# Expert-weight prefetch on the sync queue: how slot-free waits are placed around the w1/w3 and w2 loads of each expert pair

A Trainium2 kernel in raw Bass, reviewed for correctness before it was run.

## The reference

~~~python
import math
import jax, jax.numpy as jnp
from jax import lax
import numpy as np
D_MODEL = 1024
BATCH = 1
SEQ = 256
DEPTH = 1
CHUNK = 64
D_MIX = D_MODEL
D_SSM = D_MIX // 2
SSM_GROUP = 16
N_SSM_GROUPS = D_SSM // SSM_GROUP
SSM_STATE = 64
D_ATT = D_MIX - D_SSM
HEAD_DIM = 64
N_HEADS = D_ATT // HEAD_DIM
Q_BLOCK = 128
N_EXPERTS = 64
TOP_K = 8
N_EXPERT_GROUPS = 8
TOPK_GROUPS = 4
D_EXPERT = 256
D_SHARED = 256
ROUTED_SCALE = 2.5
TOKEN_BLOCK = 128
EPS = 1e-6
DT_MIN = 1e-3
DT_MAX = 1e-1
LAMBDA_RE_MAX = -1e-4
kernel_name = "hymba_s5_stickbreak_moe_block"
def rms_norm(x, g):
    xf = x.astype(jnp.float32)
    y = xf * lax.rsqrt(jnp.mean(xf * xf, axis=-1, keepdims=True) + EPS)
    return (y * g.astype(jnp.float32)).astype(x.dtype)
def s5_mixer(u, lam_re, lam_im, b_re, b_im, c_re, c_im, d_skip, log_step, w_glu, b_glu):
    f32 = jnp.float32
    bsz, seq, _ = u.shape
    uf = u.astype(f32)
    lam = lax.complex(jnp.minimum(lam_re.astype(f32), LAMBDA_RE_MAX), lam_im.astype(f32))
    step = jnp.exp(log_step.astype(f32))[:, None]
    lam_bar = jnp.exp(lam * step)
    b_mat = lax.complex(b_re.astype(f32), b_im.astype(f32))
    b_bar = ((lam_bar - 1.0) / lam)[..., None] * b_mat
    c_mat = lax.complex(c_re.astype(f32), c_im.astype(f32))
    n_chunks = seq // CHUNK
    u_c = uf.reshape(bsz, n_chunks, CHUNK, N_SSM_GROUPS, SSM_GROUP).transpose(1, 2, 0, 3, 4)
    a_chunk = jnp.broadcast_to(lam_bar, (CHUNK, bsz, N_SSM_GROUPS, SSM_STATE))
    def combine(left, right):
        a_l, b_l = left
        a_r, b_r = right
        return a_r * a_l, a_r * b_l + b_r
    def chunk_step(h0, u_blk):
        bu = jnp.einsum('cbgh,gph->cbgp', u_blk.astype(jnp.complex64), b_bar)
        bu = bu.at[0].add(lam_bar * h0)
        _, states = lax.associative_scan(combine, (a_chunk, bu), axis=0)
        y = jnp.einsum('cbgp,ghp->cbgh', states, c_mat).real
        return states[-1], y
    h0 = jnp.zeros((bsz, N_SSM_GROUPS, SSM_STATE), jnp.complex64)
    _, y = lax.scan(chunk_step, h0, u_c)
    y = y.transpose(2, 0, 1, 3, 4).reshape(bsz, seq, D_SSM)
    y = jax.nn.gelu(y + d_skip.astype(f32) * uf)
    y = y * jax.nn.sigmoid(y @ w_glu.astype(f32) + b_glu.astype(f32))
    return y.astype(u.dtype)
def stick_breaking_attention(q, k, v):
    f32 = jnp.float32
    bsz, seq, _, _ = q.shape
    qh = q.astype(f32).transpose(0, 2, 1, 3)
    kh = k.astype(f32).transpose(0, 2, 1, 3)
    vh = v.astype(f32).transpose(0, 2, 1, 3)
    scale = 1.0 / math.sqrt(HEAD_DIM)
    outs = []
    for blk in range(seq // Q_BLOCK):
        start = blk * Q_BLOCK
        end = start + Q_BLOCK
        qb = qh[:, :, start:end]
        kp = kh[:, :, :end]
        vp = vh[:, :, :end]
        z = jnp.einsum('bhqd,bhkd->bhqk', qb, kp) * scale
        t_pos = start + jnp.arange(Q_BLOCK)[:, None]
        s_pos = jnp.arange(end)[None, :]
        mask = s_pos < t_pos
        log_1m = jnp.where(mask, jax.nn.log_sigmoid(-z), 0.0)
        after = lax.cumsum(log_1m, axis=3, reverse=True) - log_1m
        w = jnp.where(mask, jnp.exp(jax.nn.log_sigmoid(z) + after), 0.0)
        outs.append(jnp.einsum('bhqk,bhkd->bhqd', w, vp))
    o = jnp.concatenate(outs, axis=2)
    return o.transpose(0, 2, 1, 3).reshape(bsz, seq, D_ATT)
def swiglu(h, w1, w3, w2):
    return (jax.nn.silu(h @ w1) * (h @ w3)) @ w2
def moe_ffn(h, w_router, router_bias, e_w1, e_w3, e_w2, s_w1, s_w3, s_w2):
    f32 = jnp.float32
    bsz, seq, d = h.shape
    ht = h.reshape(-1, d)
    n_tok = ht.shape[0]
    scores = jax.nn.sigmoid((ht @ w_router).astype(f32))
    biased = scores + router_bias.astype(f32)
    grp = biased.reshape(n_tok, N_EXPERT_GROUPS, N_EXPERTS // N_EXPERT_GROUPS)
    grp_score = jnp.sum(lax.top_k(grp, 2)[0], axis=-1)
    _, grp_idx = lax.top_k(grp_score, TOPK_GROUPS)
    grp_mask = jnp.sum(jax.nn.one_hot(grp_idx, N_EXPERT_GROUPS, dtype=f32), axis=1)
    expert_mask = jnp.repeat(grp_mask, N_EXPERTS // N_EXPERT_GROUPS, axis=1)
    sel = jnp.where(expert_mask > 0, biased, -jnp.inf)
    _, idx = lax.top_k(sel, TOP_K)
    w = jnp.take_along_axis(scores, idx, axis=1)
    w = w / jnp.sum(w, axis=-1, keepdims=True) * ROUTED_SCALE
    gate = jnp.sum(jax.nn.one_hot(idx, N_EXPERTS, dtype=f32) * w[..., None], axis=1)
    def expert_block(args):
        xb, gb = args
        a = jnp.einsum('td,edf->tef', xb, e_w1)
        b = jnp.einsum('td,edf->tef', xb, e_w3)
        act = jax.nn.silu(a) * b * gb.astype(xb.dtype)[..., None]
        return jnp.einsum('tef,efd->td', act, e_w2)
    routed = lax.map(expert_block, (ht.reshape(-1, TOKEN_BLOCK, d),
                                    gate.reshape(-1, TOKEN_BLOCK, N_EXPERTS)))
    routed = routed.reshape(n_tok, d)
    shared = swiglu(ht, s_w1, s_w3, s_w2)
    return (routed + shared).reshape(bsz, seq, d)
def setup_inputs(seed: int = 0) -> dict:
    key = jax.random.key(seed)
    ks = jax.random.split(key, 32)
    f32 = jnp.float32
    L, G, P, H = DEPTH, N_SSM_GROUPS, SSM_STATE, SSM_GROUP
    nrm = lambda k, shape, s: jax.random.normal(k, shape, f32) * s
    gain = lambda k, shape: 1.0 + 0.01 * jax.random.normal(k, shape, f32)
    d_in = D_SSM + 3 * D_ATT
    return {
        "x": jax.random.normal(ks[0], (BATCH, SEQ, D_MODEL), f32),
        "g_mix": gain(ks[1], (L, D_MODEL)),
        "w_in": nrm(ks[2], (L, D_MODEL, d_in), D_MODEL ** -0.5),
        "lam_re": -0.5 + 0.01 * jax.random.normal(ks[3], (L, G, P), f32),
        "lam_im": jnp.pi * jnp.arange(P, dtype=f32)[None, None, :]
                  + 0.01 * jax.random.normal(ks[4], (L, G, P), f32),
        "b_re": nrm(ks[5], (L, G, P, H), (2.0 * H) ** -0.5),
        "b_im": nrm(ks[6], (L, G, P, H), (2.0 * H) ** -0.5),
        "c_re": nrm(ks[7], (L, G, H, P), (2.0 * P) ** -0.5),
        "c_im": nrm(ks[8], (L, G, H, P), (2.0 * P) ** -0.5),
        "d_skip": jax.random.normal(ks[9], (L, D_SSM), f32),
        "log_step": jax.random.uniform(ks[10], (L, G), f32, math.log(DT_MIN), math.log(DT_MAX)),
        "w_glu": nrm(ks[11], (L, D_SSM, D_SSM), D_SSM ** -0.5),
        "b_glu": nrm(ks[12], (L, D_SSM), 0.01),
        "g_q": gain(ks[13], (L, HEAD_DIM)),
        "g_k": gain(ks[14], (L, HEAD_DIM)),
        "g_out_ssm": gain(ks[15], (L, D_SSM)),
        "g_out_att": gain(ks[16], (L, D_ATT)),
        "w_out": nrm(ks[17], (L, D_MIX, D_MODEL), D_MIX ** -0.5),
        "g_ffn": gain(ks[18], (L, D_MODEL)),
        "w_router": nrm(ks[19], (L, D_MODEL, N_EXPERTS), D_MODEL ** -0.5),
        "router_bias": nrm(ks[20], (L, N_EXPERTS), 0.01),
        "e_w1": nrm(ks[21], (L, N_EXPERTS, D_MODEL, D_EXPERT), D_MODEL ** -0.5),
        "e_w3": nrm(ks[22], (L, N_EXPERTS, D_MODEL, D_EXPERT), D_MODEL ** -0.5),
        "e_w2": nrm(ks[23], (L, N_EXPERTS, D_EXPERT, D_MODEL), D_EXPERT ** -0.5),
        "s_w1": nrm(ks[24], (L, D_MODEL, D_SHARED), D_MODEL ** -0.5),
        "s_w3": nrm(ks[25], (L, D_MODEL, D_SHARED), D_MODEL ** -0.5),
        "s_w2": nrm(ks[26], (L, D_SHARED, D_MODEL), D_SHARED ** -0.5),
    }
def reference(x, g_mix, w_in, lam_re, lam_im, b_re, b_im, c_re, c_im, d_skip, log_step,
              w_glu, b_glu, g_q, g_k, g_out_ssm, g_out_att, w_out, g_ffn, w_router,
              router_bias, e_w1, e_w3, e_w2, s_w1, s_w3, s_w2):
    bsz, seq, _ = x.shape
    h = x
    for l in range(DEPTH):
        hn = rms_norm(h, g_mix[l])
        proj = hn @ w_in[l]
        u, q, k, v = jnp.split(proj, [D_SSM, D_SSM + D_ATT, D_SSM + 2 * D_ATT], axis=-1)
        y_ssm = s5_mixer(u, lam_re[l], lam_im[l], b_re[l], b_im[l], c_re[l], c_im[l],
                         d_skip[l], log_step[l], w_glu[l], b_glu[l])
        q = rms_norm(q.reshape(bsz, seq, N_HEADS, HEAD_DIM), g_q[l])
        k = rms_norm(k.reshape(bsz, seq, N_HEADS, HEAD_DIM), g_k[l])
        v = v.reshape(bsz, seq, N_HEADS, HEAD_DIM)
        y_att = stick_breaking_attention(q, k, v).astype(h.dtype)
        mixed = jnp.concatenate([rms_norm(y_ssm, g_out_ssm[l]),
                                 rms_norm(y_att, g_out_att[l])], axis=-1)
        h = h + mixed @ w_out[l]
        h = h + moe_ffn(rms_norm(h, g_ffn[l]), w_router[l], router_bias[l], e_w1[l],
                        e_w3[l], e_w2[l], s_w1[l], s_w3[l], s_w2[l])
    return h
_drawn_inputs = setup_inputs
def setup_inputs(seed=0):
    import zlib
    import numpy as np
    out = dict(_drawn_inputs(seed))
    spreads = {}
    factors = {}
    for name, (base, spread) in spreads.items():
        noise = np.random.default_rng([zlib.crc32(name.encode()), seed]).standard_normal(out[name].shape)
        drawn = base * np.exp(spread * noise) if base else spread * noise
        out[name] = __import__('jax').numpy.asarray(drawn.astype(out[name].dtype))
    for name, factor in factors.items():
        out[name] = (out[name] * factor).astype(out[name].dtype)
    return out
~~~

## The kernel before

This version deadlocked:

~~~text
DeadlockException: Deadlock detected!
simulate(): machine quiescent with 10 timeline(s) still parked — deadlock:
  core 0 I-1192: parked on SemWait { wait: SyncWait { sync_type: semaphore, id: 229, ant_name: Some("w13_in0"), wait_mode: sem_ge_reg, wait_value: None, wait_reg: Some("PE_tmp_1189") }, receive_overhead_ns: 12 }
  core 0 I-1833: parked on SemWait { wait: SyncWait { sync_type: semaphore, id: 218, ant_name: Some("up_done"), wait_mode: sem_ge_reg, wait_value: None, wait_reg: Some("Activation_tmp_1830") }, receive_overhead_ns: 8 }
  core 0 I-1835: parked on DeviceAcquire { device: Engine { engine: Activation, component: WAIT_STAGE }, role: OTHER, parts: DeviceParts { mask: 65535, mode: 0 } }
  core 0 I-1837: parked on DeviceAcquire { device: Engine { engine: Activation, component: WAIT_STAGE }, role: OTHER, parts: DeviceParts { mask: 65535, mode: 0 } }
  core 0 I-1839: parked on DeviceAcquire { device: Engine { engine: Activation, component: WAIT_STAGE }, role: OTHER, parts: DeviceParts { mask: 65535, mode: 0 } }
  core 0 I-2687: parked on SemWait { wait: SyncWait { sync_type: semaphore, id: 219, ant_name: Some("silu_done"), wait_mode: sem_ge_reg, wait_value: None, wait_reg: Some("DVE_tmp_2684") }, receive_overhead_ns: 7 }
  core 0 I-2689: parked on DeviceAcquire { device: Engine { engine: DVE, component: WAIT_STAGE }, role: OTHER, parts: DeviceParts { mask: 65535, mode: 0 } }
[cut]
~~~

Parts that the change does not touch are left out, as marked.

~~~python
from contextlib import ExitStack
import numpy as np
import concourse.bass as bass
from concourse import mybir
FP32 = mybir.dt.float32
BF16 = mybir.dt.bfloat16
I32 = mybir.dt.int32
ALU = mybir.AluOpType
ACT = mybir.ActivationFunctionType
AX = mybir.AxisListType
D = 1024
T = 256
DS = 512
KT = D // 128
G, P, H = 32, 64, 16
PR = G // 2
L = 8
C = T // L
NH, DH = 8, 64
E, TOPK, NG, GE, TOPG = 64, 8, 8, 8, 4
F = 256
SLOTS = 64
EB = 8
NB = E // EB
NPAIR = EB // 2
EPS = 1e-6
ROUTED_SCALE = 2.5
BIG = 3.0e38
TWO_PI = 2 * np.pi
PI_DOWN = 3.1415925
ROUND_MAGIC = 12582912.0
RSQRT_MAGIC = 1597463007.0
# ... lines 33 to 40 left out
def build(nc, I, out):
    ctx = ExitStack()
    with ctx:
        def sb(name, words, dt=FP32, parts=128):
            return ctx.enter_context(nc.sbuf_tensor(name, [parts, words], dt))
        def sem(name):
            return ctx.enter_context(nc.semaphore(name))
        SLOT_W = 3 * 2048
# ... lines 49 to 57 left out
        ps = [ctx.enter_context(nc.psum_tensor(f"bank{i}", [128, 512], FP32)) for i in range(8)]
# ... lines 59 to 62 left out
            assert at + size <= region.shape[1], (words, at + size)
            return region[:, at:at + size]
        Et = [piece(ring, "s5", 2048) for _ in range(2)]
        EtV = [e.rearrange("p (r j h) -> p r j h", r=PR, j=L) for e in Et]
        Gm = [piece(ring, "s5", PR * 9 * H) for _ in range(2)]
        GmV = [g.rearrange("p (r j h) -> p r j h", r=PR, j=9) for g in Gm]
        Tm = piece(ring, "s5", G * 128)
        TmV = Tm.rearrange("p (g n) -> p g n", g=G)
        Em = piece(ring, "s5", PR * 2 * 128)
        EmV = Em.rearrange("p (r i s) -> p r i s", r=PR, i=2)
        U = piece(ring, "s5", G * C)
        UV = U.rearrange("p (g c) -> p g c", g=G)
        uev = piece(ring, "s5", 1024)
        par = lambda n: piece(ring, "s5", n)
        lr, li, ls, mag, th, cosv, sinv, lbr, lbi, t1, t2, t3, t4, cor, coi, den, e8r, e8i, rho = (
            par(PR) for _ in range(19))
        PW = [par(9 * PR).rearrange("p (k r) -> p k r", k=9) for _ in range(2)]
        Braw = [par(PR * H).rearrange("p (r h) -> p r h", r=PR) for _ in range(2)]
        Bbar = [par(PR * H).rearrange("p (r h) -> p r h", r=PR) for _ in range(2)]
        Ct = [par(PR * H).rearrange("p (r h) -> p r h", r=PR) for _ in range(2)]
        rot = [par(33 * PR).rearrange("p (c r) -> p c r", c=33) for _ in range(2)]
        dT = par(G)
        negtri = par(128)
        negones = par(128)
        prm = par(128)
        prm2 = par(128)
        prm3 = par(128)
        ls2 = par(2)
        dS = par(H)
        Craw = [Em[:, 512 * i:512 * i + 512].rearrange("p (b n) -> p b n", b=4) for i in range(2)]
        Kv = ring[0:H, 0:4096].rearrange("p (g n) -> p g n", g=G)
        Kdiag = par(G * H)[0:H, :].rearrange("p (g h) -> p g h", g=G)
        scan_t = [Em[:, 512 * i:512 * i + 512] for i in range(8)]
        rtmp = [uev[:, 256 * i:256 * i + 256] for i in range(4)]
        ygel = reg_d[:, 0:1024]
        ytok = reg_d[:, 1024:2048]
        hnT = reg_a[:, :].rearrange("p (k t) -> p k t", k=KT)
        hnC = reg_d[:, 0:2048].rearrange("p (k t) -> p k t", k=KT)
        mixT = hnT
        hn2T = hnT
        xs = reg_b[:, :].rearrange("p (a d) -> p a d", a=2)
        qk = reg_b[:, :].rearrange("p (a n) -> p a n", a=2)
        hs = reg_b[:, :].rearrange("p (a k m) -> p a k m", a=2, k=KT)
        v = reg_c[:, 0:1024].rearrange("p (a n) -> p a n", a=2)
        qT = reg_c[:, 1024:2048].rearrange("p (m t) -> p m t", m=4)
        kT = reg_c[:, 2048:3072].rearrange("p (m t) -> p m t", m=4)
        parts = [reg_c[:, 1024 * i:1024 * i + 1024].bitcast(BF16).rearrange("p (a k m) -> p a k m", a=2, k=KT)
                 for i in range(3)]
        sqa = reg_b[:, 0:1024].rearrange("p (m t) -> p m t", m=4)
        sqs = reg_b[:, 1024:2048].rearrange("p (m t) -> p m t", m=4)
        sigt = reg_c[:, 0:1024].rearrange("p (m t) -> p m t", m=4)
        attE = [reg_d[:, 1152 * i:1152 * i + 384] for i in range(2)]
        attL = [reg_d[:, 1152 * i + 384:1152 * i + 768] for i in range(2)]
        attW = [reg_d[:, 1152 * i + 768:1152 * i + 1152] for i in range(2)]
        sqtmp = reg_d[:, 0:2048]
        rest = reg_d[:, 0:2048].rearrange("p (a k m) -> p a k m", a=2, k=KT)
        Pm = reg_d[:, 0:512].bitcast(BF16).rearrange("p (a e s) -> p a e s", a=2, e=EB)
        PG = reg_d[:, 512:1536].rearrange("p (a e s) -> p a e s", a=2, e=EB)
        GmT = reg_a[:, 0:1024].rearrange("p (n a t) -> p n a t", n=NPAIR, a=2)
        silu_o = [reg_b[:, 256 * i:256 * i + 256] for i in range(2)]
        act_o = [reg_b[:, 512 + 256 * i:768 + 256 * i] for i in range(2)]
        actT = [reg_b[:, 1024 + 256 * i:1280 + 256 * i].rearrange("p (j s) -> p j s", j=2) for i in range(2)]
        w_in = wreg[:, :].rearrange("p (n k c) -> p n k c", n=4, k=KT)
        w_out = wreg[:, 0:8192].rearrange("p (k n) -> p k n", k=KT)
        w_glu = wreg[:, 8192:10240].rearrange("p (k n) -> p k n", k=4)
        sh13 = wreg[:, 10240:14336].rearrange("p (w k f) -> p w k f", w=2, k=KT)
        sh2 = wreg[:, 14336:16384].rearrange("p (j n) -> p j n", j=2)
        xTg = wreg[:, 0:4096].rearrange("p (k s) -> p k s", k=KT)
        ysb = wreg[:, 4096:8192].rearrange("p (n d) -> p n d", n=NPAIR)
        ringV = ring[:, :].rearrange("p (s w) -> p s w", s=4)
        slot13 = [ringV[:, s, 0:4096].rearrange("p (w k f) -> p w k f", w=2, k=KT) for s in range(4)]
        slot2 = [ringV[:, s, 4096:6144].rearrange("p (j n) -> p j n", j=2) for s in range(4)]
        rt = lambda n: piece(rt_region, "rt", n)
        rt_region = wreg[:, 8192:10240]
        w_rt = rt(KT * E).rearrange("p (k e) -> p k e", k=KT)
        two = lambda w: w.rearrange("p (a e) -> p a e", a=2)
        scores, biased, sel, repl, mask, gate_r = (two(rt(2 * E)) for _ in range(6))
        m8 = rt(2 * NG * 8).rearrange("p (a g x) -> p a g x", a=2, g=NG)
        gs = two(rt(2 * NG))
        gt_c = rt(2 * NG * NG).rearrange("p (a i j) -> p a i j", a=2, i=NG)
        eq_c = rt(2 * NG * NG).rearrange("p (a i j) -> p a i j", a=2, i=NG)
        rk1, gmask = two(rt(2 * NG)), two(rt(2 * NG))
        top8 = two(rt(16))
        mask_b = rt(E).bitcast(BF16).rearrange("p (a e) -> p a e", a=2)
        tri_b = rt(64).bitcast(BF16)
        ones_b = rt(64).bitcast(BF16)
        bias_bc = rt(E)
        lower = rt(64).rearrange("p (i j) -> p i j", i=NG)
        sm = lambda n: piece(small, "small", n)
        g_mix, g_ffn = sm(KT), sm(KT)
        gq, gk = sm(1), sm(1)
        g_os, g_oa, b_glu = sm(4), sm(4), sm(4)
        ones_col = sm(1)
        ssx, nm, ny, nt, nh = sm(2), sm(32), sm(32), sm(32), sm(32)
        ssqk = sm(32)
        sso = sm(4)
        rso = sm(4)
        iota = sm(SLOTS)
        PADE = E + EB
        pos = sm(2 * PADE).rearrange("p (a e) -> p a e", a=2)
        gate = sm(2 * PADE).rearrange("p (a e) -> p a e", a=2)
        passes = small[:, taken["small"]:taken["small"] + 1].bitcast(I32)
        taken["small"] += 1
        mx = sm(2)
        gsum = sm(2)
        pos_b, gate_b = sm(2 * EB), sm(2 * EB)
        pos_b, gate_b = (w.rearrange("p (a e) -> p a e", a=2) for w in (pos_b, gate_b))
        names = """x_in gm_in params_in gains_in b_in c_in wu_in wq_in wk_in wv_in wo_in glu_in sh_in wr_in bias_in
        ident_ready negtri_ready iota_ready trib_ready onesb_ready lower_ready
        ones_ready ssx_ready xs_ready xT_even xT_odd xt_done spread_ready par_t_done par_evac ct_evac
        step_ready a_ready th_ready exps_ready u_done u_evac U_ready qk_done qk_evac qk_normed
        v_done v_evac gq_ready qkT_done qkT_act qkT_dve
        Et_ready Bbar_ready G_ready E_done E_act E_dve K_done K_evac diag_ready T_zero T_dma V_done S_ready
        z_done zc_ready e_ready ln_ready sp_ready L_ready zi_done w_ready wm_ready pv_done pv_act
        y5_done y5_gelu ytok_ready yT_done yT_act yT_dve zg_done sig_ready sqs_ready ys_ready sso_done sso_evac
        opa_done ops_done h_ready ssh_ready hs_ready hT_done hT_act hT_dve p1_ready rest_ready p2_ready
        parts_ready lg_done scores_ready mask_ready pos_done route_ready pbuilt
        slots_chain pos_moved dve_chain pool_chain sh_up sh_silu sh_act sh_T sh_actT shd_done shared_added
        gath_done xa xd gt_done gm_act gm_dve up_done silu_done act_ready t_done actT_ready down_done ya yd
        comb_mm comb_done out_done""".split()
        S = {n: sem(n) for n in names}
        w13_in = [sem(f"w13_in{s}") for s in range(4)]
        w2_in = [sem(f"w2_in{s}") for s in range(4)]
        def chunked(ap):
            return ap.rearrange("p (c q a) -> p a q c", q=4, a=2)
        block = ctx.enter_context(nc.Block())
        @block.sync
        def _(sp):
            xv = I["x"].rearrange("o (c q a) d -> q c (o a d)", q=4, a=2)
            for q in range(4):
                sp.dma_start(acc[32 * q:32 * q + 32, :], xv[q]).then_inc(S["x_in"], 16)
            sp.dma_start(g_mix, I["g_mix"].rearrange("o (p k) -> (o p) k", k=KT)).then_inc(S["gm_in"], 16)
            wi = I["w_in"].rearrange("o (p k) (n c) -> n (o p) k c", k=KT, n=4)
            sp.dma_start(w_in[:, 0], wi[0]).then_inc(S["wu_in"], 16)
            lam = "o (r i) p -> (o r) (i p)"
            sp.dma_start(prm[0:PR, :], I["lam_re"].rearrange(lam, i=2)).then_inc(S["params_in"], 16)
            sp.dma_start(prm2[0:PR, :], I["lam_im"].rearrange(lam, i=2)).then_inc(S["params_in"], 16)
            sp.dma_start(ls2[0:PR, :], I["log_step"].rearrange("o (r i) -> (o r) i", i=2)).then_inc(S["params_in"], 16)
            sp.dma_start(dS[0:G, :], I["d_skip"].rearrange("o (g h) -> (o g) h", h=H)).then_inc(S["params_in"], 16)
            for i, n in enumerate(("c_re", "c_im")):
                cv = I[n].rearrange("o (b g) h p -> (o g h) b p", b=4)
                for half in range(2):
                    sp.dma_start(Craw[i][:, :, 64 * half:64 * half + 64], cv).then_inc(S["c_in"], 16)
            for i, n in enumerate(("b_re", "b_im")):
                bv = I[n].rearrange("o (r i) p h -> (o i p) r h", i=2)
                sp.dma_start(Braw[i], bv).then_inc(S["b_in"], 16)
            for n in (1, 2, 3):
                sp.dma_start(w_in[:, n], wi[n]).then_inc(S[("", "wq_in", "wk_in", "wv_in")[n]], 16)
            for t, n in ((gq, "g_q"), (gk, "g_k")):
                for i in range(2):
                    sp.dma_start(t[64 * i:64 * i + 64, :], I[n].rearrange("o (d i) -> (o d) i", i=1)).then_inc(S["gains_in"], 16)
            with nc.allow_non_contiguous_dma(reason="three vectors of 512 values"):
                for t, n in ((g_os, "g_out_ssm"), (g_oa, "g_out_att"), (b_glu, "b_glu")):
                    sp.dma_start(t, I[n].rearrange("o (k p) -> p (o k)", p=128)).then_inc(S["gains_in"], 16)
            sp.dma_start(g_ffn, I["g_ffn"].rearrange("o (p k) -> (o p) k", k=KT)).then_inc(S["gains_in"], 16)
            sp.wait_ge(S["qk_done"], 2)
            sp.dma_start(w_out, I["w_out"].rearrange("o (k p) n -> p (o k) n", k=KT)).then_inc(S["wo_in"], 16)
            sp.wait_ge(S["qk_done"], 4)
            sp.dma_start(w_glu, I["w_glu"].rearrange("o (k p) n -> p (o k) n", k=4)).then_inc(S["glu_in"], 16)
            sp.wait_ge(S["T_zero"], 1)
            sp.wait_ge(S["diag_ready"], 1)
            for j in range(L):
                sp.dma_start(TmV[16 * j:16 * j + 16, :, 16 * j:128], Kv[:, :, 0:128 - 16 * j]).then_inc(S["T_dma"], 16)
            sp.wait_ge(S["v_done"], 2)
            for w, n in enumerate(("s_w1", "s_w3")):
                sp.dma_start(sh13[:, w], I[n].rearrange("o (p k) f -> (o p) k f", k=KT)).then_inc(S["sh_in"], 16)
            sp.dma_start(sh2, I["s_w2"].rearrange("o (p j) n -> (o p) j n", j=2)).then_inc(S["sh_in"], 16)
            w1v = I["e_w1"].rearrange("o e (p k) f -> (o e) p k f", k=KT)
            w3v = I["e_w3"].rearrange("o e (p k) f -> (o e) p k f", k=KT)
            w2v = I["e_w2"].rearrange("o e (p j) n -> (o e) p j n", j=2)
            def load_pair(b, p):
                for i in range(2):
                    s = 2 * (p % 2) + i
                    e = b * EB + (2 * p + i)
                    sp.dma_start(slot13[s][:, 0], w1v[bass.ds(e, 1)].rearrange("o p k f -> (o p) k f")).then_inc(w13_in[s], 16)
                    sp.dma_start(slot13[s][:, 1], w3v[bass.ds(e, 1)].rearrange("o p k f -> (o p) k f")).then_inc(w13_in[s], 16)
                for i in range(2):
                    s = 2 * (p % 2) + i
                    e = b * EB + (2 * p + i)
                    sp.dma_start(slot2[s], w2v[bass.ds(e, 1)].rearrange("o p j n -> (o p) j n")).then_inc(w2_in[s], 16)
            def after_pair(n):
                sp.wait_ge(S["up_done"], n - 1)
                sp.wait_ge(S["down_done"], n - 1)
            sp.wait_ge(S["y5_done"], 2)
            load_pair(0, 0)
            load_pair(0, 1)
            sp.wait_ge(S["zg_done"], 4)
            sp.dma_start(w_rt, I["w_router"].rearrange("o (p k) e -> (o p) k e", k=KT)).then_inc(S["wr_in"], 16)
            sp.dma_start(bias_bc, I["router_bias"].to_broadcast([128, E])).then_inc(S["bias_in"], 16)
            with sp.Fori(0, NB - 1) as b:
                for p, nb in ((2, b), (3, b), (0, b + 1), (1, b + 1)):
                    after_pair(nb * NPAIR + p)
                    load_pair(nb, p)
            for p in (2, 3):
                after_pair((NB - 1) * NPAIR + p)
                load_pair(NB - 1, p)
            sp.wait_ge(S["route_ready"], 1)
            n_pass = sp.value_load(passes[0:1, :], min_val=1, max_val=4)
            with sp.If(n_pass > 1):
                with sp.Fori(1, n_pass) as r:
                    with sp.Fori(0, NB) as b:
                        for p in range(NPAIR):
                            after_pair((r * NB + b) * NPAIR + p)
                            load_pair(b, p)
            sp.wait_ge(S["comb_done"], n_pass * (NB * 4))
            ov = out.rearrange("o (c q a) d -> q c (o a d)", q=4, a=2)
            for q in range(4):
                sp.dma_start(ov[q], acc[32 * q:32 * q + 32, :]).then_inc(S["out_done"], 16)
            sp.wait_ge(S["out_done"], 64)
        @block.gpsimd
        def _(pool):
            n = [0]
            def step(ins):
                n[0] += 1
                ins.then_inc(S["pool_chain"], 1)
                pool.wait_ge(S["pool_chain"], n[0])
            step(nc.gpsimd.memset(ident[:, :], 0.0))
            nc.gpsimd.affine_select(out=ident[:, :], in_=ident[:, :], compare_op=ALU.not_equal, fill=1.0,
                                    base=0, pattern=[[-1, 128]], channel_multiplier=1).then_inc(S["ident_ready"], 1)
            nc.gpsimd.memset(Tm, 0.0).then_inc(S["T_zero"], 1)
            step(nc.gpsimd.memset(negtri[:, :], -1.0))
            nc.gpsimd.affine_select(out=negtri[:, :], in_=negtri[:, :], compare_op=ALU.is_ge, fill=0.0,
                                    base=0, pattern=[[-1, 128]], channel_multiplier=1).then_inc(S["negtri_ready"], 1)
            nc.gpsimd.iota(iota, pattern=[[1, SLOTS]], base=0, channel_multiplier=0,
                           allow_small_or_imprecise_dtypes=True).then_inc(S["iota_ready"], 1)
            def causal(buf, done):
                d = buf.rearrange("p (b t) -> p b t", b=3)[:, 0::2, :]
                nc.gpsimd.affine_select(out=d, in_=d, compare_op=ALU.is_gt, fill=0.0, base=0,
                                        pattern=[[0, 2], [1, 128]], channel_multiplier=-1).then_inc(S[done], 1)
            for i in range(NH + 1):
                if i < NH:
                    pool.wait_ge(S["sp_ready"], i + 1)
                    causal(attL[i % 2], "L_ready")
                if i >= 1:
                    pool.wait_ge(S["w_ready"], i)
                    causal(attW[(i - 1) % 2], "wm_ready")
            pool.wait_ge(S["zg_done"], 4)
            step(nc.gpsimd.memset(tri_b, 1.0))
            nc.gpsimd.affine_select(out=tri_b, in_=tri_b, compare_op=ALU.is_gt, fill=0.0, base=0,
                                    pattern=[[1, 128]], channel_multiplier=-1).then_inc(S["trib_ready"], 1)
            nc.gpsimd.memset(ones_b, 1.0).then_inc(S["onesb_ready"], 1)
            step(nc.gpsimd.memset(lower, 1.0))
            nc.gpsimd.affine_select(out=lower, in_=lower, compare_op=ALU.is_gt, fill=0.0, base=0,
                                    pattern=[[1, NG], [-1, NG]], channel_multiplier=0).then_inc(S["lower_ready"], 1)
            pool.wait_ge(S["p2_ready"], 1)
            pool.wait_ge(S["rest_ready"], 1)
            nc.gpsimd.tensor_tensor(parts[2], rest, parts[1], ALU.subtract).then_inc(S["parts_ready"], 1)
        @block.tensor
        def _(pe):
            def mm(out_, lhsT, rhs, start=True, stop=True, **kw):
                return nc.tensor.matmul(out_, lhsT, rhs, start=start, stop=stop, **kw)
            pe.wait_ge(S["ident_ready"], 1)
            pe.wait_ge(S["xs_ready"], 2)
            xsv = xs.rearrange("p a (m k) -> p a k m", k=KT)
            for k in range(KT):
                for a in range(2):
                    last = nc.tensor.transpose(ps[k][:, 128 * a:128 * a + 128], xsv[:, a, k, :], ident[:, :])
                last.then_inc(S["xt_done"], 1)
            pe.wait_ge(S["params_in"], 16 * 4)
            pe.wait_ge(S["spread_ready"], 1)
            pe.wait_ge(S["xT_odd"], 4)
            for n, t in enumerate((prm, prm2, prm3)):
                nc.tensor.transpose(ps[7][:, 16 * n:16 * n + 16], t[0:PR, :], ident[0:PR, 0:PR])
            nc.tensor.transpose(ps[7][0:16, 64:96], dS[0:G, :], ident[0:G, 0:G]).then_inc(S["par_t_done"], 1)
            pe.wait_ge(S["c_in"], 16 * 4)
            pe.wait_ge(S["xT_even"], 4)
            for i in range(2):
                for b in range(4):
                    last = nc.tensor.transpose(ps[5 + i][:, 128 * b:128 * b + 128], Craw[i][:, b, :], ident[:, :])
                last.then_inc(S["par_t_done"], 1)
            pe.wait_ge(S["wu_in"], 16)
            for a in range(2):
                for k in range(KT):
                    last = mm(ps[a][:, :], hnC[:, k, 128 * a:128 * a + 128], w_in[:, 0, k, :], k == 0, k == KT - 1)
                last.then_inc(S["u_done"], 1)
            pe.wait_ge(S["par_evac"], 1)
            pe.wait_ge(S["ct_evac"], 4)
            for n in (1, 2):
                pe.wait_ge(S[("", "wq_in", "wk_in")[n]], 16)
                for a in range(2):
                    for k in range(KT):
                        last = mm(ps[1 + n + 2 * a][:, :], hnT[:, k, 128 * a:128 * a + 128], w_in[:, n, k, :], k == 0, k == KT - 1)
                    last.then_inc(S["qk_done"], 1)
            pe.wait_ge(S["Et_ready"], 1)
            pe.wait_ge(S["u_evac"], 2)
            for n in range(8):
                if n >= 2:
                    pe.wait_ge(S["E_act" if n % 2 == 0 else "E_dve"], n // 2)
                for m in range(4):
                    r, i = (4 * n + m) // 2, m % 2
                    last = nc.tensor.transpose(ps[n % 2][:, 128 * m:128 * m + 128],
                                               Et[i][:, 128 * r:128 * r + 128], ident[:, :])
                last.then_inc(S["E_done"], 1)
            pe.wait_ge(S["Bbar_ready"], 1)
            pe.wait_ge(S["G_ready"], 1)
            for n in range(8):
                if n < 2:
                    pe.wait_ge(S["E_act" if n % 2 == 0 else "E_dve"], 4)
                else:
                    pe.wait_ge(S["K_evac"], n - 1)
                for m in range(4):
                    r, rows = 4 * (n // 2) + m, slice(64 * (n % 2), 64 * (n % 2) + 64)
                    for i in range(2):
                        last = mm(ps[n % 2][0:16, 128 * m:128 * m + 128], Bbar[i][rows, r, :],
                                  GmV[i][rows, r, 0:8, :], i == 0, i == 1)
                last.then_inc(S["K_done"], 1)
            pe.wait_ge(S["K_evac"], 8)
            pe.wait_ge(S["U_ready"], 1)
            for i in range(2):
                for g in range(G):
                    r, s0 = g // 2, 64 * (g % 2)
                    last = mm(ps[i][s0:s0 + 64, C * r:C * r + C], EmV[:, r, i, s0:s0 + 64], UV[:, g, :])
                last.then_inc(S["V_done"], 1)
            pe.wait_ge(S["wv_in"], 16)
            for a in range(2):
                for k in range(KT):
                    last = mm(ps[6 + a][:, :], hnT[:, k, 128 * a:128 * a + 128], w_in[:, 3, k, :], k == 0, k == KT - 1)
                last.then_inc(S["v_done"], 1)
            pe.wait_ge(S["qk_normed"], 2)
            for n in range(4):
                for m in range(2):
                    for a in range(2):
                        c0 = 512 * (n // 2) + 128 * (2 * (n % 2) + m)
                        last = nc.tensor.transpose(ps[2 + n][:, 256 * m + 128 * a:256 * m + 128 * a + 128],
                                                   qk[:, a, c0:c0 + 128], ident[:, :])
                last.then_inc(S["qkT_done"], 1)
            def scores_of(h):
                m, rows = h // 2, slice(64 * (h % 2), 64 * (h % 2) + 64)
                z = ps[2 + h % 4]
                if h >= 4:
                    pe.wait_ge(S["w_ready"], h - 3)
                mm(z[:, 0:256], kT[rows, m, 0:128], qT[rows, m, :], True, False, skip_group_check=True)
                mm(z[:, 256:384], kT[rows, m, 128:256], qT[rows, m, 128:256], False, False,
                   skip_group_check=True).then_inc(S["z_done"], 1)
            def add_logs(h):
                z, Lm = ps[2 + h % 4], attL[h % 2]
                pe.wait_ge(S["L_ready"], h + 1)
                mm(z[:, 0:256], negtri[:, :], Lm[:, 0:256], False, False, skip_group_check=True)
                mm(z[:, 128:256], negones[:, :], Lm[:, 256:384], False, False, skip_group_check=True)
                mm(z[:, 256:384], negtri[:, :], Lm[:, 256:384], False, True, skip_group_check=True).then_inc(S["zi_done"], 1)
            def values_of(h):
                m, rows = h // 2, slice(64 * (h % 2), 64 * (h % 2) + 64)
                o = ps[6 + m % 2]
                if h % 2 == 0 and h >= 4:
                    pe.wait_ge(S["pv_act"], m - 1)
                pe.wait_ge(S["wm_ready"], h + 1)
                mm(o[rows, 0:256], v[:, 0, DH * h:DH * h + DH], attW[h % 2][:, 0:256], True, False, skip_group_check=True)
                last = mm(o[rows, 128:256], v[:, 1, DH * h:DH * h + DH], attW[h % 2][:, 256:384], False, True, skip_group_check=True)
                last.then_inc(S["pv_done"], 1)
            pe.wait_ge(S["qkT_act"], 2)
            pe.wait_ge(S["qkT_dve"], 2)
            pe.wait_ge(S["v_evac"], 2)
            pe.wait_ge(S["ones_ready"], 1)
            pe.wait_ge(S["negtri_ready"], 1)
            scores_of(0)
            scores_of(1)
            for h in range(NH + 1):
                if h < NH:
                    add_logs(h)
                    if h + 2 < NH:
                        scores_of(h + 2)
                if h >= 1:
                    values_of(h - 1)
            pe.wait_ge(S["S_ready"], 1)
            pe.wait_ge(S["T_dma"], L * 16)
            Sr, Si = (scan_t[n].rearrange("p (r c) -> p r c", r=PR) for n in (4, 5))
            for g in range(G):
                r, rows = g // 2, slice(64 * (g % 2), 64 * (g % 2) + 64)
                o = ps[g % 2][:, C * r:C * r + C]
                mm(o, GmV[0][rows, r, 1:9, :], Sr[rows, r, :], True, False)
                mm(o, GmV[1][rows, r, 1:9, :], Si[rows, r, :], False, False)
                last = mm(o, TmV[:, g, :], UV[:, g, :], False, True)
                if g >= G - 2:
                    last.then_inc(S["y5_done"], 1)
# ... lines 437 to 521 left out
            def up(it, p):
                for i in range(2):
                    pe.wait_ge(w13_in[2 * (p % 2) + i], (it * 2 + (p // 2 + 1)) * 32)
                for k in range(KT):
                    for i in range(2):
                        e = 2 * p + i
                        last = mm(ps[p % 2][64 * i:64 * i + 64, :], xTg[:, k, SLOTS * e:SLOTS * e + SLOTS],
                                  slot13[2 * (p % 2) + i][:, :, k, :], k == 0, k == KT - 1)
                last.then_inc(S["up_done"], 1)
            def turn(it, p):
                n = it * NPAIR + p
                pe.wait_ge(S["act_ready"], n + 1)
                av = act_o[p % 2].rearrange("p (m j) -> p j m", j=2)
# ... lines 535 to 537 left out
            def down(it, p):
                n = it * NPAIR + p
                pe.wait_ge(S["actT_ready"], n + 1)
                for i in range(2):
# ... lines 542 to 544 left out
                for hf in range(2):
                    for j in range(2):
                        for i in range(2):
                            last = mm(ps[2 + hf][64 * i:64 * i + 64, :], actT[p % 2][:, j, 64 * i:64 * i + 64],
                                      slot2[2 * (p % 2) + i][:, j, 512 * hf:512 * hf + 512], j == 0, j == 1)
                last.then_inc(S["down_done"], 1)
            def batch(r, b):
                it = r * NB + b
                pe.wait_ge(S["pbuilt"], r * (NB + 1) + b + 1)
                pe.wait_ge(S["comb_done"], it * 4)
                for k in range(KT):
# ... lines 556 to 561 left out
                for a in range(2):
                    pe.wait_ge(S["xa" if a == 0 else "xd"], it * 4 + 4)
                    for n in range(NPAIR):
                        last = nc.tensor.transpose(ps[6 + a][:, 128 * n:128 * n + 128],
                                                   PG[:, a, 2 * n:2 * n + 2, :], ident[:, :])
# ... lines 567 to 580 left out
                pe.wait_ge(S["gm_dve"], it + 1)
                pe.wait_ge(S["ya"], it * NPAIR + NPAIR)
                pe.wait_ge(S["yd"], it * NPAIR + NPAIR)
                for c in range(4):
                    a, hf = c // 2, c % 2
                    if c >= 2:
                        pe.wait_ge(S["comb_done"], it * 4 + (c - 1))
                    for n in range(NPAIR):
                        last = mm(ps[6 + c % 2][:, :], GmT[:, n, a, :], ysb[:, n, 512 * hf:512 * hf + 512], n == 0, n == NPAIR - 1)
                    last.then_inc(S["comb_mm"], 1)
            with pe.Fori(0, NB) as b:
                batch(0, b)
            n_pass = pe.value_load(passes[0:1, :], min_val=1, max_val=4)
            with pe.If(n_pass > 1):
                with pe.Fori(1, n_pass) as r:
                    with pe.Fori(0, NB) as b:
                        batch(r, b)
        @block.scalar
        def _(act):
# ... lines 600 to 698 left out
            def silu(it, p):
                act.wait_ge(S["up_done"], it * NPAIR + (p + 1))
                nc.scalar.activation(silu_o[p % 2], ps[p % 2][:, 0:256], ACT.Silu).then_inc(S["silu_done"], 1)
            def turned(it, p):
                act.wait_ge(S["t_done"], it * NPAIR + (p + 1))
                copy(actT[p % 2], ps[4 + p % 2][:, 0:256].rearrange("p (j s) -> p j s", j=2)).then_inc(S["actT_ready"], 1)
            def y_out(it, p):
                act.wait_ge(S["down_done"], it * NPAIR + (p + 1))
                copy(ysb[:, p, 0:512], ps[2][:, :]).then_inc(S["ya"], 1)
            def batch(r, b):
                it = r * NB + b
                for k in range(0, KT, 2):
                    act.wait_ge(S["gath_done"], it * KT + (k + 1))
                    copy(xTg[:, k, :], ps[6][:, :], scale=g_ffn[:, k:k + 1]).then_inc(S["xa"], 1)
                act.wait_ge(S["gt_done"], it * 2 + 1)
                copy(GmT[:, :, 0, :], ps[6][:, :].rearrange("p (n t) -> p n t", n=NPAIR)).then_inc(S["gm_act"], 1)
                silu(it, 0)
                silu(it, 1)
# ... lines 717 to 725 left out
                y_out(it, 3)
            with act.Fori(0, NB) as b:
                batch(0, b)
            n_pass = act.value_load(passes[0:1, :], min_val=1, max_val=4)
            with act.If(n_pass > 1):
                with act.Fori(1, n_pass) as r:
                    with act.Fori(0, NB) as b:
                        batch(r, b)
        @block.vector
        def _(dve):
# ... lines 736 to 1036 left out
            def activate(it, p):
                dve.wait_ge(S["silu_done"], it * NPAIR + (p + 1))
                tt(act_o[p % 2], silu_o[p % 2], ps[p % 2][:, 256:512], ALU.mult).then_inc(S["act_ready"], 1)
            def y_out(it, p):
                dve.wait_ge(S["down_done"], it * NPAIR + (p + 1))
                nc.vector.tensor_copy(ysb[:, p, 512:1024], ps[3][:, :]).then_inc(S["yd"], 1)
            def batch(r, b):
                it = r * NB + b
                for k in range(1, KT, 2):
                    dve.wait_ge(S["gath_done"], it * KT + (k + 1))
                    ts(xTg[:, k, :], ps[7][:, :], g_ffn[:, k:k + 1], ALU.mult).then_inc(S["xd"], 1)
                dve.wait_ge(S["gt_done"], it * 2 + 2)
                nc.vector.tensor_copy(GmT[:, :, 1, :], ps[7][:, :].rearrange("p (n t) -> p n t", n=NPAIR)).then_inc(S["gm_dve"], 1)
                activate(it, 0)
                activate(it, 1)
                build_slots(r * (NB + 1) + (b + 1), b + 1)
                activate(it, 2)
                y_out(it, 0)
# ... lines 1055 to 1059 left out
                for c in range(4):
                    dve.wait_ge(S["comb_mm"], it * 4 + (c + 1))
                    part = acc[:, 512 * c:512 * c + 512]
                    tt(part, part, ps[6 + c % 2][:, :], ALU.add).then_inc(S["comb_done"], 1)
            with dve.Fori(0, NB) as b:
                batch(0, b)
            n_pass = dve.value_load(passes[0:1, :], min_val=1, max_val=4)
            with dve.If(n_pass > 1):
                with dve.Fori(1, n_pass) as r:
                    dve.wait_ge(S["gt_done"], r * (NB * 2))
                    ts(pos[:, :, 0:E], pos[:, :, 0:E], -float(SLOTS), ALU.add).then_inc(S["pos_moved"], 1)
                    dve.wait_ge(S["pos_moved"], r)
                    build_slots(r * (NB + 1), 0)
                    with dve.Fori(0, NB) as b:
                        batch(r, b)
_INS = ["x", "g_mix", "w_in", "lam_re", "lam_im", "b_re", "b_im", "c_re", "c_im", "d_skip", "log_step", "w_glu",
        "b_glu", "g_q", "g_k", "g_out_ssm", "g_out_att", "w_out", "g_ffn", "w_router", "router_bias", "e_w1", "e_w3",
        "e_w2", "s_w1", "s_w3", "s_w2"]
def kernel(**inputs):
# ... lines 1079 to 1084 left out
    for name in _INS:
        a = _np.ascontiguousarray(inputs[name])
        arrays[f"in_{name}"] = a
        args[name] = nc.dram_tensor(f"in_{name}", a.shape, _mybir.dt.from_np(a.dtype), kind="ExternalInput").ap()
    out = nc.dram_tensor("out_h", (1, T, D), FP32, kind="ExternalOutput").ap()
# ... lines 1090 to 1093 left out
~~~

## The change

Expert weights are streamed into four ring slots, two per expert pair, so pair n reuses the slots of pair n-2. The change moves the slot-free waits inside `load_pair`: the w1/w3 halves are refilled as soon as the up projection of pair n-2 has finished, and the w2 part once its down projection has finished. The up weights of a later pair can then arrive while an earlier pair is still in its activation and down stages, which the software-pipelined TensorE order needs. The first two pairs are still loaded without a slot wait, after `y5_done`.

~~~diff
--- before.py
+++ after.py
@@ -229,42 +229,40 @@
             sp.dma_start(sh2, I["s_w2"].rearrange("o (p j) n -> (o p) j n", j=2)).then_inc(S["sh_in"], 16)
             w1v = I["e_w1"].rearrange("o e (p k) f -> (o e) p k f", k=KT)
             w3v = I["e_w3"].rearrange("o e (p k) f -> (o e) p k f", k=KT)
             w2v = I["e_w2"].rearrange("o e (p j) n -> (o e) p j n", j=2)
-            def load_pair(b, p):
+            def load_pair(b, p, n=None):
+                if n is not None:
+                    sp.wait_ge(S["up_done"], n - 1)
                 for i in range(2):
                     s = 2 * (p % 2) + i
                     e = b * EB + (2 * p + i)
                     sp.dma_start(slot13[s][:, 0], w1v[bass.ds(e, 1)].rearrange("o p k f -> (o p) k f")).then_inc(w13_in[s], 16)
                     sp.dma_start(slot13[s][:, 1], w3v[bass.ds(e, 1)].rearrange("o p k f -> (o p) k f")).then_inc(w13_in[s], 16)
+                if n is not None:
+                    sp.wait_ge(S["down_done"], n - 1)
                 for i in range(2):
                     s = 2 * (p % 2) + i
                     e = b * EB + (2 * p + i)
                     sp.dma_start(slot2[s], w2v[bass.ds(e, 1)].rearrange("o p j n -> (o p) j n")).then_inc(w2_in[s], 16)
-            def after_pair(n):
-                sp.wait_ge(S["up_done"], n - 1)
-                sp.wait_ge(S["down_done"], n - 1)
             sp.wait_ge(S["y5_done"], 2)
             load_pair(0, 0)
             load_pair(0, 1)
             sp.wait_ge(S["zg_done"], 4)
             sp.dma_start(w_rt, I["w_router"].rearrange("o (p k) e -> (o p) k e", k=KT)).then_inc(S["wr_in"], 16)
             sp.dma_start(bias_bc, I["router_bias"].to_broadcast([128, E])).then_inc(S["bias_in"], 16)
             with sp.Fori(0, NB - 1) as b:
                 for p, nb in ((2, b), (3, b), (0, b + 1), (1, b + 1)):
-                    after_pair(nb * NPAIR + p)
-                    load_pair(nb, p)
+                    load_pair(nb, p, nb * NPAIR + p)
             for p in (2, 3):
-                after_pair((NB - 1) * NPAIR + p)
-                load_pair(NB - 1, p)
+                load_pair(NB - 1, p, (NB - 1) * NPAIR + p)
             sp.wait_ge(S["route_ready"], 1)
             n_pass = sp.value_load(passes[0:1, :], min_val=1, max_val=4)
             with sp.If(n_pass > 1):
                 with sp.Fori(1, n_pass) as r:
                     with sp.Fori(0, NB) as b:
                         for p in range(NPAIR):
-                            after_pair((r * NB + b) * NPAIR + p)
-                            load_pair(b, p)
+                            load_pair(b, p, (r * NB + b) * NPAIR + p)
             sp.wait_ge(S["comb_done"], n_pass * (NB * 4))
             ov = out.rearrange("o (c q a) d -> q c (o a d)", q=4, a=2)
             for q in range(4):
                 sp.dma_start(ov[q], acc[32 * q:32 * q + 32, :]).then_inc(S["out_done"], 16)
~~~

## The check

The check is the build for the chip, then a run in the instruction-level simulator with its race detector on. The run must end, and the outputs must be finite and agree with the reference within bounds. The ways it can end:

A. it passes
B. a data race: two accesses to the same memory (SBUF, PSUM or DRAM) that nothing orders, a PSUM bank conflict among them
C. a semaphore race: a wait that different increments can meet, or an increment or clear that is not ordered with a wait and can change what the wait sees
D. deadlock or hang: instructions wait on each other for ever, whether the build finds the cycle, the simulator stops, or the run times out
E. NaN or inf turns up in an output or on the way
F. wrong values: finite, but they differ from the reference by more than the check allows
G. a read of memory that was never written or still holds another tile's data, or an access out of bounds
H. the build refuses the kernel: no space, an operand or instruction that the hardware rules do not allow, or a check of the builder such as low-precision accumulation
I. the chip stops the program with an error

## The review, before the run

**Deadlock, the first risk.** The old log has PE parked on `w13_in0`, ACT on `up_done` and DVE on `silu_done`. This fits PE at `up(0, 2)`, which waits for (0·2+2)·32 = 64 on slot 0. SP had loaded pair 2 only after `down_done >= 1`, so PE must issue `up(2)` before `down(0)`.

In the new code pair 2's w1/w3 load needs only `up_done >= 1`, which `up(0)` gives. PE passes `up(2)` and reaches `down(0)`, whose w2 came with the unconditional first load.

SP is still one in-order queue. Its order is w13(2), wait down≥1, w2(2), wait up≥2, w13(3), wait down≥2, w2(3), wait up≥3, w13(4). `up(3)` therefore needs `down(0)` to precede it on PE.

The PE order is in cut lines 567–580. Fourteen lines fit the `gt_done` increment, twelve stage calls and the `gm_act` wait. DVE's visible `activate(it, 2)` then `y_out(it, 0)` fits up0, up1, turn0, up2, down0, turn1, up3, down1 and so on. With that order there is no cycle. If `up(3)` preceded `down(0)`, it would hang again. This is the place that deserves the least trust.

Across batches, w13(4b+4) sits behind down≥4b+2, w13(4b+5) behind down≥4b+3, and w13(4b+6) behind down≥4b+4. All are reached by the end of batch b. w13(4b+6) also needs up≥4b+5, which `up(0)` of the next batch gives.

**Load counts.** Two initial pairs, 7·4 in the `Fori` and two in the tail make 32 = NB·NPAIR. In the loop, n runs 4b+2 to 4b+5, then 30 and 31. Each slot receives two loads per batch, 32 increments each on `w13_in`, matching PE's `(it * 2 + (p // 2 + 1)) * 32`. Later passes use `(r * NB + b) * NPAIR + p`, which continues the count.

**Slot reuse.** `up_done >= n-1` means pairs 0 to n-2 have finished reading `slot13`. `down_done >= n-1` says the same for `slot2`. The regions are disjoint (0:4096 and 4096:6144 of a slot), so the earlier w13 refill cannot touch w2 bytes still in use. PE has passed its wait for the old load before the new load can increment the same semaphore, so no wait can be met by the wrong DMA.

**PSUM banks.**
- `ps[0]`/`ps[1]`: `turn` waits on `act_ready`, which follows silu and activate, before the bank is rewritten two pairs later.
- ACT and DVE do not read one up bank together, because `activate` waits on `silu_done`.
- `ps[2]`/`ps[3]`: ACT and DVE each drain their own bank. The waits on `ya`/`yd` before rewriting are probably in cut lines 542–544.
- `ps[6]`/`ps[7]`: `gm_act` should be waited on in the cut line before the visible `gm_dve` wait; combine chunks 2 and 3 wait on `comb_done`, and the next gather waits for `it * 4`.

**SBUF reuse.** `silu_o`, `act_o`, `actT`, `xTg`, `ysb` and `GmT` are rewritten only after a PE increment that follows their last PE read in program order. `acc` is accumulated by DVE alone and stored after `n_pass * (NB * 4)`.

**Shapes.** w2 rows follow f = 2p+j, and `act_o.rearrange("p (m j) -> p j m")` matches. `acc` columns 512·c match c = 2a+hf. Up and down accumulate the two experts in partitions 0–63 and 64–127. The Trainium skill's PSUM page measures accumulation state per bank and 32-partition quadrant, so the two `start` flags do not disturb each other.

**Unseen code that first runs now.** Down, combine, the last `build_slots` on the padded columns `E..E+EB`, and the pass count had not been simulated to the end. The pad must be initialised in cut lines. With a mean of 32 tokens per expert against 64 slots, one pass is likely. Routing near-ties and the earlier mixer numerics cannot be checked from here.

**Builder.** The register expression n now lives across four DMAs; this is a small extra register need.

Chances: A 0.73, B 0.05, C 0.02, D 0.08, E 0.01, F 0.06, G 0.02, H 0.02, I 0.01.

Forecast: A

## The result

The version passed the check.

## Why

**The earlier deadlock.** On SP in the old version, `after_pair(nb * NPAIR + p)` stands before `load_pair(nb, p)`. For pair 2 it waits `up_done >= 1` and `down_done >= 1` before any load of that pair. The PE lines that order the stages are left out, but the park shows that `up` of pair 2 stands before `down` of pair 0.

PE was printed as parked on `w13_in0`. The printed row gives the wait value only as a register, but the code narrows it down. Slot 0 serves p = 0 and p = 2. The first p = 0 is loaded with no slot wait. A later p = 0 comes after a whole batch, whose combine waits on `ya` and `yd` for all four pairs. That leaves p = 2, first met on trip 0, with value (0·2+2)·32 = 64. So PE waited for w1/w3 of pair 2, SP held that load for `down_done >= 1`, and `down` of pair 0 stood behind PE's wait. ACT on `up_done` and DVE on `silu_done` follow from this. SP's own row is not printed.

**Why the cycle is gone.** In the new code the w1/w3 load of pair n has only `sp.wait_ge(S["up_done"], n - 1)` directly in front of it. For pair 2 that is `up_done >= 1`, which `up` of pair 0 gives. PE passes `up` of pair 2 and reaches `down` of pair 0, whose w2 was loaded without a slot wait.

**The remaining coupling.** SP is one queue. The w1/w3 load of pair 3 still stands behind `sp.wait_ge(S["down_done"], n - 1)` of pair 2, which is `down_done >= 1`. PE must therefore issue `down` of pair 0 before `up` of pair 3. Those PE lines are left out, but the run ended, so they have that order. A schedule with four ups before the first down would have hung again (not run).

**Slot reuse.** Pair n takes the slots of pair n-2. `up_done >= n-1` means the ups of pairs 0 to n-2 have finished with `slot13`, and `down_done >= n-1` says the same for `slot2`. The two are disjoint columns, 0:4096 and 4096:6144, so an early w1/w3 refill cannot touch w2 still in use. Guarding w2 by `up_done` instead, or waiting for n-2, would let a DMA overwrite weights still to be read (not run).

**Counts.** There are 2 + 7·4 + 2 = 32 pair loads in the first pass, equal to NB·NPAIR. Each slot gets two loads per batch of 32 increments, as `(it * 2 + (p // 2 + 1)) * 32` expects. The next load on a slot cannot start before `up` has used the last one, so its increments cannot fill an earlier wait.

**Not settled.** The number of passes that ran is not shown, so the `n_pass > 1` branch may not have executed. The cut routing, slot-building and stage code is vouched for only by the passing result. No timing is shown.

## On a chip

No run on a chip is shown, so the pass leaves open real DMA timing and whether the earlier w1/w3 refill saves any time. The order itself should carry over as far as the code shows: every visible weight wait is for a full count, which is the condition for landed data that the Trainium skill's page "DMA: Bandwidth & Descriptors" gives.

## The review in hindsight

The forecast was right. The step that decided it was tracing the old park to `up(0, 2)` and then noting that "pair 2's w1/w3 load needs only `up_done >= 1`". The review did not stop there. It saw that SP is still one in-order queue, wrote out the order of its waits, and named a PE order that would hang again, `up(3)` before `down(0)`. It supported the good order from the visible DVE sequence, `activate(it, 2)` then `y_out(it, 0)`, and from the number of missing lines.

One real flaw lies in the SBUF line. It says `silu_o` is rewritten only after an increment that follows its "last PE read", but PE never reads `silu_o`. DVE reads it in `activate`. The protection runs through `act_ready`: `turn` waits for it on PE, and with `turn` of pair n placed before `up` of pair n+2, as the review infers, the next `silu` on that buffer comes after DVE's read. The conclusion stands, for another reason than the one given.

## What to carry to other kernels

When one in-order queue loads several parts of a buffer, put each slot-free wait directly before the load it protects. A wait for a late reader placed before an early part's load can close a cycle with a consumer that needs the early part first.
After splitting such a wait, write out the whole queue again, because later loads still stand behind the wait that was moved. Compare that list with the consumer's program order, and check each wait value against the last reader of the slot being reused.
